# A change to a kernel

A Trainium2 kernel in raw Bass. Each change is traced through the code before it is run; then its result is given, and at the end why.

## The inputs

From the reference program:

~~~python
D_MODEL = 2048
BATCH = 1
SEQ = 256
DEPTH = 2
D_MIX = D_MODEL
RET_HEADS = 4
RET_DIM = D_MIX // 4
RET_HEAD_DIM = RET_DIM // RET_HEADS
RET_CHUNK = 128
ROPE_BASE = 10000.0
HG_HEADS = 4
HG_DIM = D_MIX // 4
HG_HEAD_DIM = HG_DIM // HG_HEADS
HG_CHUNK = 64
M_DIM = D_MIX - RET_DIM - HG_DIM
M_HEAD_DIM = 64
M_HEADS = M_DIM // M_HEAD_DIM
M_GROUPS = 2
M_STATE = 128
M_CONV = 4
M_CHUNK = 128
M_CONV_DIM = M_DIM + 2 * M_GROUPS * M_STATE
D_FF = 4 * D_MODEL
DEEPNORM_ALPHA = (2 * DEPTH) ** 0.25
DEEPNORM_BETA = (8 * DEPTH) ** -0.25
LN_EPS = 1e-5
RMS_EPS = 1e-6
N_ADA = 6
IN_SPLITS = (RET_DIM, RET_DIM, RET_DIM, RET_DIM,
             HG_DIM, HG_DIM, HG_DIM, HG_DIM,
             M_DIM, M_CONV_DIM, M_HEADS)
IN_COLS = 4 * RET_DIM + 4 * HG_DIM + M_DIM + M_CONV_DIM + M_HEADS
kernel_name = "hymba_style_ret_hgrn2_ssd_deepnorm_adaln"
_drawn_inputs = setup_inputs
def setup_inputs(seed: int = 0) -> dict:
    key = jax.random.key(seed)
    ks = jax.random.split(key, 20)
    f32 = jnp.float32
    nrm = lambda k, shp, s: jax.random.normal(k, shp, f32) * s
    dt0 = jnp.exp(jax.random.uniform(ks[12], (DEPTH, M_HEADS), f32, math.log(1e-3), math.log(1e-1)))
    return {
        "x": nrm(ks[0], (BATCH, SEQ, D_MODEL), 1.0),
        "c": nrm(ks[1], (BATCH, D_MODEL), 1.0),
        "positions": jnp.tile(jnp.arange(SEQ, dtype=jnp.int32)[None], (BATCH, 1)),
        "lb_logits": nrm(ks[2], (DEPTH, HG_DIM), 0.1),
        "w_in": nrm(ks[3], (DEPTH, D_MODEL, IN_COLS), D_MODEL ** -0.5),
        "w_out": nrm(ks[4], (DEPTH, D_MIX, D_MODEL), D_MIX ** -0.5 * DEEPNORM_BETA),
        "w_ada": nrm(ks[5], (DEPTH, D_MODEL, N_ADA * D_MODEL), 0.3 * D_MODEL ** -0.5),
        "b_ada": nrm(ks[6], (DEPTH, N_ADA * D_MODEL), 0.02),
        "ln_g": 1.0 + nrm(ks[7], (DEPTH, 2, D_MODEL), 0.02),
        "ln_b": nrm(ks[8], (DEPTH, 2, D_MODEL), 0.02),
        "hg_norm_w": 1.0 + nrm(ks[9], (DEPTH, HG_DIM), 0.02),
        "m_conv_w": nrm(ks[10], (DEPTH, M_CONV, M_CONV_DIM), M_CONV ** -0.5),
        "m_conv_b": nrm(ks[11], (DEPTH, M_CONV_DIM), 0.02),
        "m_dt_bias": dt0 + jnp.log(-jnp.expm1(-dt0)),
        "m_a_log": jnp.log(jax.random.uniform(ks[13], (DEPTH, M_HEADS), f32, 1.0, 16.0)),
        "m_d": 1.0 + nrm(ks[14], (DEPTH, M_HEADS), 0.02),
        "m_norm_w": 1.0 + nrm(ks[15], (DEPTH, M_DIM), 0.02),
        "w1": nrm(ks[16], (DEPTH, D_MODEL, D_FF), D_MODEL ** -0.5),
        "w2": nrm(ks[17], (DEPTH, D_FF, D_MODEL), D_FF ** -0.5 * DEEPNORM_BETA),
    }
def setup_inputs(seed=0):
    import zlib
    import numpy as np
    out = dict(_drawn_inputs(seed))
    spreads = {}
    factors = {'lb_logits': 5.962, 'hg_norm_w': 8.0, 'm_conv_b': 5.687, 'm_d': 8.0, 'm_norm_w': 7.327}
    for name, (base, spread) in spreads.items():
        noise = np.random.default_rng([zlib.crc32(name.encode()), seed]).standard_normal(out[name].shape)
        drawn = base * np.exp(spread * noise) if base else spread * noise
        out[name] = __import__('jax').numpy.asarray(drawn.astype(out[name].dtype))
    for name, factor in factors.items():
        out[name] = (out[name] * factor).astype(out[name].dtype)
    return out
~~~

## The kernel

This version passes the check below. Parts that the changes do not touch are left out, as marked.

~~~python
import math
from contextlib import ExitStack
import numpy as np
import concourse.bass as bass
from concourse import mybir
ALU = mybir.AluOpType
ACT = mybir.ActivationFunctionType
AX = mybir.AxisListType
F32 = mybir.dt.float32
F32R = mybir.dt.float32r
BF16 = mybir.dt.bfloat16
I32 = mybir.dt.int32
ds = bass.ds
P = 128
D = 2048
SEQ = 256
DEPTH = 2
KT = D // P
DFF = 4 * D
IN_COLS = 6672
UW = 1024
RAW_SLOTS, W_SLOTS = 10, 6
PRO_SLOTS = 16
AHEAD = 4
ADA_LAG = 6
NPASS = 25
NUNIT = NPASS * KT
FF0 = 9
TAIL, LAST_TAIL = 4, 6
H_AT = {0: 0, 1: 1, 2: 2, 4: 3, 6: 4, 8: 5, 10: 6, 12: 7}
RES_AT = {4: (0, 0), 5: (0, 1), 7: (1, 0), 8: (1, 1), 10: (2, 0), 11: (2, 1), 14: (3, 0), 15: (3, 1)}
BY_POOL = [[], []]
GROUPS = 4
ALPHA = (2 * DEPTH) ** 0.25
LN_EPS, RMS_EPS = 1e-5, 1e-6
ADA_SEQ = [0, 1, 2, 3, 6, 7, 8, 9, 4, 5, 10, 11, 12, 13, 14, 15, 18, 19, 20, 21, 16, 17, 22, 23]
ADA_POS = {q: s for s, q in enumerate(ADA_SEQ)}
ADA_PLAN = [[(6, 0, 18), (7, 19, 34), (8, 35, 50), (9, 75, 92), (4, 93, 106), (5, 107, 134),
# ... lines 39 to 41 left out
ADA_AT = [{}, {}]
ADA_DUE = [{due: q for q, _, due in plan} for plan in ADA_PLAN]
# ... lines 44 to 48 left out
OUT_ORDER = [4, 5, 6, 7, 0, 1, 2, 3] + list(range(8, 16))
TWO_PI = 2 * math.pi
# ... lines 51 to 53 left out
MAGIC = 1.5 * 2.0 ** 23
K_ID, K_TRI, K_DG = 0, 128, 128 + 384
K_KEEP = K_DG + 1024
K_ML = K_KEEP
K_LM, K_FREQ = K_ML + 9 * 128, K_ML + 9 * 128 + 1024
K_ALL = K_FREQ + 64
T_C, T_HGW, T_CB, T_MNW, T_CW, T_LB, T_LNG, T_LNB = 192, 208, 216, 240, 256, 352, 360, 408
def constants():
# ... lines 62 to 82 left out
    k[:, K_FREQ:K_FREQ + 64] = np.float32(1.0) / (np.float32(10000.0) ** expo)
    return k
def hybrid_trunk(nc, x, c, positions, lb_logits, w_in, w_out, w_ada, b_ada, ln_g, ln_b, hg_norm_w,
                 m_conv_w, m_conv_b, m_dt_bias, m_a_log, m_d, m_norm_w, w1, w2, consts, out):
    with ExitStack() as ctx:
        place = {"at": (nc.sbuf_base + 63) // 64 * 64}
        def sb(name, shape, dt=F32, at=None):
            size = int(np.prod(shape[1:])) * (2 if dt == BF16 else 4)
            if at is None:
                at = place["at"]
                place["at"] += (size + 31) // 32 * 32
            t = nc.alloc_sbuf_tensor_at(name, shape, dt, offset=at)
            return t
        base = place["at"]
        X = sb("X", [P, 2, D])
        DIAG = sb("DIAG", [P, P], at=place["at"])
# ... lines 99 to 105 left out
        RAW = sb("RAW", [P, RAW_SLOTS, UW])
        WL = sb("WL", [P, RAW_SLOTS, UW], F32R, at=raw_at)
        WH = sb("WH", [P, W_SLOTS, UW], F32R)
        ADR = sb("ADR", [P, 2, UW])
        ACC = sb("ACC", [P, UW])
        K = sb("K", [P, K_KEEP])
        MLR = sb("MLR", [P, 9 * P], F32R)
        LM = sb("LM", [P, 8 * P], BF16)
        COS = sb("COS", [P, 2, 64])
        SIN = sb("SIN", [P, 2, 64])
        PT = sb("PT", [P, 456])
        ADA = sb("ADA", [P, DEPTH * 96])
        CT = sb("CT", [P, KT])
        LBT = sb("LBT", [P, DEPTH * 4])
        OML = sb("OML", [P, DEPTH * 4])
        MD = sb("MD", [P, DEPTH * 16])
        DTB = sb("DTB", [16, DEPTH])
        NA = sb("NA", [16, DEPTH])
        SC = sb("SC", [P, 2, KT])
        SH = sb("SH", [P, 2, KT])
        IDR = sb("IDR", [16, 16], F32R)
# ... lines 127 to 135 left out
        BN = sb("BN", [P, 2, 4, 6])
        MV = sb("MV", [P, 2, 2])
        NMR = sb("NMR", [P, 2])
        EPS = sb("EPS", [P, 1])
        RV = sb("RV", [P, 8])
        RR = sb("RR", [P, 8])
        RA = sb("RA", [P, 8])
        SSQ = sb("SSQ", [P, 8])
        DTC = sb("DTC", [P, 2, 2, 16])
        CROSSK = sb("CROSSK", [P, P])
        IDLE = sb("IDLE", [P, 4])
        ACT_IDLE = sb("ACT_IDLE", [P, 1])
        SM = sb("SM", [P, P])
        SX = sb("SX", [P, P])
        w_at = place["at"]
        KB = 1024
        def W(name, kb, shape, dt=F32):
            return sb(name, shape, dt, at=w_at + kb * KB)
        XS = W("XS", 0, [P, 2, 1024])
        QT = W("QT", 8, [P, 4, SEQ])
        KTt = W("KTt", 12, [P, 4, SEQ])
        LF = W("LF", 16, [P, 2, 512])
        LFh = W("LFh", 16, [P, 2, 512], F32R)
        LFl = W("LFl", 4, [P, 2, 512], F32R)
        V = W("V", 20, [P, 2, 512])
        SG = W("SG", 24, [P, 2, 512])
        MS = W("MS", 28, [P, 8, P])
# ... lines 163 to 166 left out
        E, EQ = E2[:, 0], EQ2[:, 0]
        U = sb("U", [P, 8, SEQ], at=t2h_at + 8 * KB)
        CV = sb("CV", [P, 8, SEQ], at=t2l_at + 8 * KB)
        XD = sb("XD", [P, 2, 1024], at=t2h_at + 8 * KB)
        BU = W("BU", 4, [P, 4, SEQ])
        DTR = W("DTR", 1, [16, SEQ])
        BC = W("BC", 8, [P, 4, SEQ])
        CB2 = W("CB2", 12, [P, 4, SEQ])
        SB = W("SB", 12, [P, 2, 384])
        DTW = [sb(f"DTW{i}", [16, SEQ], at=w_at + (28 + i) * KB) for i in range(4)]
        CUM = sb("CUM", [16, SEQ], at=t2l_at + 14 * KB)
        CUMh = sb("CUMh", [16, SEQ], F32R, at=t2h_at)
        CUMl = sb("CUMl", [16, SEQ], F32R, at=t2h_at + 1 * KB)
        DTT = sb("DTT", [16, SEQ], at=t2l_at + 15 * KB)
        MW = sb("MW", [P, 2, 2, 384], at=t2l_at + 8 * KB)
        QK = W("QK", 20, [P, 2, 1024])
# ... lines 183 to 185 left out
        RSG = W("RSG", 12, [P, 2, 512])
        RQT = sb("RQT", [P, 4, SEQ], at=t2h_at + 8 * KB)
        RKT = sb("RKT", [P, 4, SEQ], at=t2h_at + 12 * KB)
        SR = sb("SR", [P, 4, 384], at=t2l_at + 8 * KB)
        RO = W("RO", 28, [P, 2, 512])
        ZS = W("ZS", 20, [P, 2, 1024])
        JUNK = W("JUNK", 24, [P, 8, P])
        TX = W("TX", 0, [P, 4, SEQ])
        TM = {1: W("TM1", 20, [P, 4, SEQ]), 2: W("TM2", 8, [P, 4, SEQ])}
        TM[3] = TM[2]
        HJ = W("HJ", 0, [P, P])
        LNG = W("LNG", 8, [P, D])
        GB = W("GB", 16, [P, D])
        LNB = W("LNB", 24, [P, D])
        Y4 = W("Y4", 0, [P, 4, 512])
        R, SQ = Y4[:, 0:2, :], Y4[:, 2:4, :]
        PACC = [[ACC, W("ACC2", 24, [P, UW])], [W("ACC3", 28, [P, UW]), W("ACC4", 4, [P, UW])]]
        RAW2 = sb("RAW2", [P, PRO_SLOTS - RAW_SLOTS, UW], at=t2h_at)
        ST = W("ST", 0, [P, 4, P])
        CS = W("CS", 3, [KT, P])
        LMs = W("LMs", 8, [P, 1024])
        FREQ = W("FREQ", 12, [P, 64])
        POSI = sb("POSI", [P, 2], I32, at=w_at + 13 * KB)
        POSF = W("POSF", 14, [P, 2])
        ANG = W("ANG", 16, [P, 2, 64])
        RND = W("RND", 17, [P, 2, 64])
        S2 = W("S2", 18, [P, 2, 64])
        E16 = W("E16", 19, [P, KT])
        LX = W("LX", 20, [P, 8])
        LMX = W("LMX", 21, [P, 4])
        AL = W("AL", 22, [16, DEPTH])
        PB = [ctx.enter_context(nc.psum_tensor(f"PB{i}", [P, 512], F32)) for i in range(8)]
        class Signal:
            def __init__(self, name, per=0, first=0):
                self.sem = ctx.enter_context(nc.semaphore(name))
                self.per, self.first = per, first
            def at(self, layer, count):
                return self.first + layer * self.per + count
        raw_in = [Signal(f"raw_in{i}", 0, 16 * 64 // PRO_SLOTS) for i in range(RAW_SLOTS)]
        raw2_in = [Signal(f"raw2_in{i}") for i in range(PRO_SLOTS - RAW_SLOTS)]
        hi_done = Signal("hi_done", NUNIT)
        lo_done = Signal("lo_done", NUNIT - len(BY_POOL[0]))
        lo_pool = Signal("lo_pool", len(BY_POOL[0]))
        unit_done = Signal("unit_done", NUNIT, W_SLOTS)
        set_free = Signal("set_free", 7)
        ada_in = [Signal(f"ada_in{i}", 16 * 96) for i in range(2)]
        ada_mac = Signal("ada_mac", 192, 64 + 2)
        ada_sum = Signal("ada_sum", 12, 4)
        ada_cols = Signal("ada_cols", 12, 4)
        tail = Signal("tail", 6)
        x_ready = Signal("x_ready", 12, 6)
        x_res = Signal("x_res", 2)
        x_out = Signal("x_out")
        xT = Signal("xT", 16)
        hT_hi = Signal("hT_hi", 32)
        hT_tx = Signal("hT_tx", 32)
        hT_ready = Signal("hT_ready", 32)
        cols_set = Signal("cols_set", 2)
        t2_T = Signal("t2_T", 3)
        t2_hi = Signal("t2_hi", 16)
        t2_ready = Signal("t2_ready", 16)
        rs_in = Signal("rs_in", 5)
        rs_act = Signal("rs_act", 5)
        ln_u = Signal("ln_u")
        ln_diag = Signal("ln_diag")
        ln_w = Signal("ln_w")
        rs_out = Signal("rs_out", 3)
        hg_f = Signal("hg_f", 4)
        hg_k = Signal("hg_k", 1)
        hg_lnf = Signal("hg_lnf", 1)
        hg_logT = Signal("hg_logT", 1)
        hg_log = Signal("hg_log", 1)
        hg_lo = Signal("hg_lo", 1)
        hg_x = Signal("hg_x", 8)
        hg_e = Signal("hg_e", 8)
        hg_eq = Signal("hg_eq", 8)
# ... lines 262 to 329 left out
            def __init__(self, eng, sig):
                self.eng, self.sig, self.n = eng, sig, 0
            def __call__(self, ins):
                ins.then_inc(self.sig.sem, 1)
                self.n += 1
                self.eng.wait_ge(self.sig.sem, self.n)
# ... lines 336 to 344 left out
        ident = K[:, K_ID:K_ID + P]
        ones = K[:, K_TRI + P:K_TRI + P + 1]
        ones_all = K[:, K_TRI + P:K_TRI + 2 * P]
        HG_X, HG_X1, HG_S, HG_M = [2, 5, 8, 11], [3, 6, 9, 12], [6, 9, 12, 15], [7, 10, 13, 15]
        HG_O = [(2, 8), (2, 11), (2, 14), (3, 4), (3, 8), (3, 11), (3, 14), (4, 4)]
        CONV = [(3, 4), (3, 5), (3, 7), (3, 8), (3, 10), (3, 11), (3, 13), (3, 14)]
        HG_EARLY = (1, 5)
        M_CUM, M_ARG = [3, 4, 5, 6, 7, 8, 10, 11], [4, 5, 6, 7, 8, 9, 11, 12]
        M_MUL, M_Y = [5, 6, 7, 8, 9, 10, 12, 13], [6, 7, 8, 9, 11, 12, 13, 14]
        def ada_bank(n):
            return 1 if n < 2 * KT else 3
        def width(p):
            return 528 if p == 3 else UW
        def bank(p, b):
            return PB[4 * (p % 2) + b]
        def work(p, b):
            return PB[4 * (1 - p % 2) + b]
        def is_gate(q):
            return q % 12 // 2 in (2, 5)
        def cols_at(layer, q):
            return ADA_POS[12 * layer + q] + 1
        def ada_arrived(a):
            return ada_in[a % 2].sem, 16 * ((a - 64) // 2 + 1)
        def ada_added(a):
            return a + 1 + 2
        def pro_slot(a):
            i = a % PRO_SLOTS
            return (RAW[:, i, :], raw_in[i].sem) if i < RAW_SLOTS else (RAW2[:, i - RAW_SLOTS, :],
                                                                        raw2_in[i - RAW_SLOTS].sem)
        def by_pool(layer, n):
            return n in BY_POOL[layer]
        def lo_ready(layer, n):
            before = sum(u <= n for u in BY_POOL[layer])
            if by_pool(layer, n):
                return lo_pool.sem, lo_pool.at(layer, before)
            return lo_done.sem, lo_done.at(layer, n + 1 - before)
        def raw_slot(layer, n):
            return (layer * NUNIT + n) % RAW_SLOTS
        def raw_landed(layer, n):
            return raw_in[0].first + 16 * ((layer * NUNIT + n) // RAW_SLOTS + 1)
        def wh_slot(layer, n):
            return (layer * NUNIT + n) % W_SLOTS
        def unit_width(n):
            return width(n // KT) if n < FF0 * KT else UW
        def bc(ap, shape):
            return ap.broadcast_to(shape)
        block = ctx.enter_context(nc.Block())
        @block.sync
        def _(sp):
            def ada_load(a):
                q, k = divmod(a, 16)
                if a >= 64 + 2:
                    sp.wait_ge(ada_mac.sem, ada_added(a - 2))
                row, col = ADA_SEQ[q] // 12 * D + k * P, ADA_SEQ[q] % 12 * UW
                sp.dma_start(ADR[:, a % 2, :], w_ada_r[row:row + P, col:col + UW]).then_inc(ada_in[a % 2].sem, 16)
            def raw_load(layer, n, src):
                slot = raw_slot(layer, n)
                if layer == 0 and n < RAW_SLOTS:
                    sp.wait_ge(ada_mac.sem, 2 + 64 - PRO_SLOTS + n + 1)
                else:
                    sp.wait_ge(unit_done.sem, unit_done.at(layer, n + 1) - RAW_SLOTS)
                w = src.shape[1]
                sp.dma_start(RAW[:, slot, 0:w], src).then_inc(raw_in[slot].sem, 16)
# ... lines 408 to 413 left out
            for layer in range(DEPTH):
                for p in range(FF0):
                    for kt in range(KT):
                        n = p * KT + kt
# ... lines 418 to 424 left out
                for g in range(GROUPS):
                    for m in range(4 * KT):
                        s, kt = divmod(m, KT)
                        n = FF0 * KT + g * 64 + m
                        if s < 2:
                            src = w1_r[ds(layer * D + kt * P, P), ds(g * D + s * UW, UW)]
# ... lines 431 to 442 left out
        def _(pool):
# ... lines 444 to 450 left out
            pool.wait_ge(pro_x.sem, 16)
            pool.memset(NMR[:, :], 0.0).then_inc(x_ready.sem, 6)
            pool.wait_ge(ada_mac.sem, 64 + 2)
            for dst, src in ((LMs[:, :], consts[:, K_LM:K_LM + 1024]), (MLR[:, :], consts[:, K_ML:K_LM]),
                             (K[:, K_DG:], consts[:, K_DG:K_KEEP])):
                pool.dma_start(dst, src).then_inc(pro_k.sem, 16)
            def add_y(layer, k, half):
                for b in range(4):
                    r, col = b // 2, half * UW + (b % 2) * 512
                    pool.wait_ge(gated.sem, gated.at(layer, k + b + 1))
                    xc = X[:, r, col:col + 512]
                    pool.tensor_tensor(xc, xc, Y4[:, b, :], ALU.add).then_inc(x_add.sem, 1)
            def load_ln(layer, s):
                pool.dma_start(LNG[:, :], ln_g_r[ds(layer * 2 + s, 1), :].squeeze(0).partition_broadcast(P)
                               ).then_inc(ln_gb_in.sem, 16)
                pool.dma_start(LNB[:, :], ln_b_r[ds(layer * 2 + s, 1), :].squeeze(0).partition_broadcast(P)
                               ).then_inc(ln_gb_in.sem, 16)
            def load_gate_bias(layer, s, half):
                pool.dma_start(GB[:, half * UW:(half + 1) * UW],
                               b_ada[ds(layer, 1), (2 + 3 * s) * D + half * UW:(2 + 3 * s) * D + (half + 1) * UW
                                     ].squeeze(0).partition_broadcast(P)).then_inc(gb_in[half].sem, 16)
            for layer in range(DEPTH):
                for p in range(FF0):
                    for kt in range(KT):
                        at, n = (p, kt), p * KT + kt
# ... lines 476 to 520 left out
        def _(act):
# ... lines 522 to 550 left out
            act.activation(AL[:, :], AL[:, :], ACT.Exp).then_inc(pro_act.sem, 1)
            act.wait_ge(pro_dve.sem, 1)
            act.activation(LX[:, :], LX[:, :], ACT.Exp).then_inc(pro_act.sem, 1)
            act.wait_ge(pro_dve.sem, 2)
            act.activation(SIN[:, :, :], ANG[:, :, :], ACT.Sin).then_inc(pro_act.sem, 1)
            act.activation(S2[:, :, :], ANG[:, :, :], ACT.Sin, scale=0.5).then_inc(pro_act.sem, 1)
            def hi_split(layer, n):
                w, k = unit_width(n), raw_slot(layer, n)
                act.wait_ge(raw_in[k].sem, raw_landed(layer, n))
                act.wait_ge(unit_done.sem, unit_done.at(layer, n + 1) - W_SLOTS)
                act.activation(WH[:, wh_slot(layer, n), 0:w], RAW[:, k, 0:w], ACT.Copy).then_inc(hi_done.sem, 1)
            def t_out(tt_, src, k, dst, hi_sig, scale, bias):
                for j in range(2):
                    s = scale[:, j:j + 1] if scale is not None else 1.0
                    b = bias[:, j:j + 1] if bias is not None else 0.0
                    cols = src[:, j * SEQ:(j + 1) * SEQ]
                    act.activation(tt_[:, (k + j) % 4, :], cols, ACT.Identity, bias=b, scale=s)
                    act.activation(dst[:, j, :], cols, ACT.Identity, bias=b, scale=s).then_inc(hi_sig.sem, 1)
            def h_tiles(layer, s, b):
                if b == 0:
                    act.wait_ge(cols_set.sem, cols_set.at(layer, s + 1))
                act.wait_ge(xT.sem, xT.at(layer, 8 * s + b + 1))
                for j in range(2):
                    kt = 2 * b + j
                    cols = work(s * FF0, b % 4)[:, j * SEQ:(j + 1) * SEQ]
                    bias, scale = SH[:, s, kt:kt + 1], SC[:, s, kt:kt + 1]
                    act.activation(HTh[:, kt, :], cols, ACT.Identity, bias=bias, scale=scale).then_inc(hT_hi.sem, 1)
                    if kt >= 4:
                        act.wait_ge(hT_ready.sem, hT_ready.at(layer, 16 * s + kt - 3))
                    act.activation(TX[:, kt % 4, :], cols, ACT.Identity, bias=bias, scale=scale
                                   ).then_inc(hT_tx.sem, 1)
            def t2_chunk(layer, which, p, banks, kt0, count0, weights=None):
                act.wait_ge(t2_T.sem, t2_T.at(layer, which))
                for i, b in enumerate(banks):
                    kt, k = kt0 + 2 * i, count0 + 2 * i
                    if k >= 6:
                        act.wait_ge(t2_ready.sem, t2_ready.at(layer, k - 2))
                    t_out(TM[which], work(p, b), k, T2h[:, kt:kt + 2, :], t2_hi,
                          None if weights is None else weights[:, 2 * i:2 * i + 2], None)
            def rsqrt(layer, k, cols):
                act.wait_ge(rs_in.sem, rs_in.at(layer, k))
                act.activation(RA[:, 0:cols], RV[:, 0:cols], ACT.Sqrt).then_inc(rs_act.sem, 1)
            def ln_sqrt(count, r0, r1):
                act.wait_ge(rs_in.sem, count)
                act.activation(RA[:, r0:r1], MV[:, r0:r1, 1], ACT.Sqrt, bias=EPS[:, 0:1]).then_inc(rs_act.sem, 1)
            def scale_ln(layer, s):
                act.wait_ge(ln_gb_in.sem, ln_gb_in.at(layer, 32 * (s + 1)))
                act.activation(LNG[:, :], LNG[:, :], ACT.Copy, scale=ALPHA)
                act.activation(LNB[:, :], LNB[:, :], ACT.Copy, scale=ALPHA).then_inc(ln_scaled.sem, 1)
            def next_split(layer, n):
                if n < NUNIT:
                    hi_split(layer, n)
                elif layer + 1 < DEPTH:
                    hi_split(layer + 1, n - NUNIT)
            def layer_norm(layer, s, n):
                for m in range(n - 2, n + 1):
                    next_split(layer, m)
                if 2 * layer + s + 1 < 2 * DEPTH:
                    ln_sqrt(rs_in.at(layer, 4 + s), 0, 2)
                else:
                    for r in range(2):
                        ln_sqrt(rs_in.at(layer, 4 + s + r), r, r + 1)
                if 2 * layer + s + 1 < 2 * DEPTH:
                    h_tiles(layer + s, 1 - s, 0)
                next_split(layer, n + 1)
# ... lines 616 to 644 left out
            def conv_tap3(layer, p, src, dst, first, count):
                act.wait_ge(set_free.sem, set_free.at(layer, p + 1))
                for j in range(count):
                    t = first + j
                    act.activation(dst[:, j, :], src[:, j, :], ACT.Identity, bias=cCB[:, t:t + 1],
                                   scale=cCW[:, 3, t:t + 1]).then_inc(cv_in.sem, 1)
            def hg_out(layer, i, p):
                h, t = divmod(i, 2)
                act.wait_ge(hg_o.sem, hg_o.at(layer, i + 1))
                o = work(p, 2)[:, 0:P]
                act.activation(LF[:, t, h * P:(h + 1) * P], o, ACT.Copy)
                act.activation(HJ[:, :], o, ACT.Square, accum_out=SSQ[:, t * 4 + h:t * 4 + h + 1]
                               ).then_inc(hg_oe.sem, 1)
# ... lines 658 to 663 left out
            for layer in range(DEPTH):
                for p in range(FF0):
                    for kt in range(KT):
                        n = p * KT + kt
                        if W_SLOTS <= n + AHEAD < FF0 * KT + 2:
                            hi_split(layer, n + AHEAD)
                        at = (p, kt)
# ... lines 671 to 777 left out
                        if at == (7, 7):
                            t2_chunk(layer, 3, 7, (0, 1, 2, 3), 8, 8, cMNW)
                layer_norm(layer, 0, FF0 * KT + AHEAD)
                for g in range(GROUPS):
                    def relu_square(s, b):
                        k, kt = g * 8 + 4 * s + b, 8 * s + 2 * b
                        if b == 0:
                            act.wait_ge(unit_done.sem, unit_done.at(layer, KT * (FF0 + g * 4 + s + 1)))
                            act.wait_ge(x_add.sem, x_add.at(layer, 8 + g * 8))
                        if s or b >= 2:
                            act.wait_ge(ff_sq.sem, ff_sq.at(layer, k - 1))
                        act.activation(R[:, b % 2, :], bank(FF0 + s, b)[:, :], ACT.Relu).then_inc(ff_relu.sem, 1)
                        act.wait_ge(ff_relu.sem, ff_relu.at(layer, k + 1))
                        act.activation(T2h[:, kt:kt + 2, :], R[:, b % 2, :], ACT.Square).then_inc(ff_hi.sem, 1)
                    for m in range(4 * KT):
                        s, kt = divmod(m, KT)
                        n = FF0 * KT + g * 64 + m
                        if (g or m + AHEAD >= W_SLOTS) and n + AHEAD < NUNIT + 2:
                            next_split(layer, n + AHEAD)
                        if g == 0 and s == 0 and kt % 2 == 0 and kt < 14:
# ... lines 798 to 804 left out
        def _(dve):
            link = Order(dve, order["dve"])
            tt, ts, stt = dve.tensor_tensor, dve.tensor_scalar, dve.scalar_tensor_tensor
            def ada_mul(a):
                q, k = divmod(a, 16)
                w = ADR[:, a % 2, :]
                dve.wait_ge(*ada_arrived(a))
                if k == 0:
                    dve.wait_ge(ada_sum.sem, q)
                    ins = ts(ACC[:, :], w, CT[:, 0:1], None, ALU.mult)
                else:
                    dve.wait_ge(ada_mac.sem, ada_added(a - 1))
                    ins = stt(ACC[:, :], w, CT[:, k:k + 1], ACC[:, :], ALU.mult, ALU.add)
                ins.then_inc(ada_mac.sem, 1)
            def ada_out(sum_count, col, bank_ap):
                dve.wait_ge(ada_sum.sem, sum_count)
                tt(ADA[:, ds(col, 8)], bank_ap[:, 0:8], PT[:, ds(col, 8)], ALU.add).then_inc(ada_cols.sem, 1)
            def gate_out(q, p):
                layer, s, half = q // 12, q % 12 // 6, q % 2
                dve.wait_ge(ada_sum.sem, ADA_POS[q] + 1)
                dve.wait_ge(gb_in[half].sem, gb_in[half].at(layer, 16 * (s + 1)))
                for h in range(2):
                    gb = GB[:, half * UW + h * 512:half * UW + (h + 1) * 512]
                    ins = stt(gb, work(p, 2 + h)[:, :], 1.0, gb, ALU.add, ALU.add)
                ins.then_inc(ada_cols.sem, 1)
            def conditioning_out(q, p, b):
                if is_gate(q):
                    gate_out(q, p)
                else:
                    ada_out(ADA_POS[q] + 1, q * 8, work(p, b))
            def layer_cols(layer):
                dve.tensor_copy(cHGW[:, :], PT[:, ds(layer * 4 + T_HGW, 4)])
                dve.tensor_copy(cCB[:, :], PT[:, ds(layer * 12 + T_CB, 12)])
                dve.tensor_copy(cMNW[:, :], PT[:, ds(layer * 8 + T_MNW, 8)])
                dve.tensor_copy(cCW[:, :, :], PT[:, ds(layer * 48 + T_CW, 48)])
                dve.tensor_copy(cLB[:, :], LBT[:, ds(layer * 4, 4)])
                dve.tensor_copy(cOML[:, :], OML[:, ds(layer * 4, 4)])
                dve.tensor_copy(cMD[:, :], MD[:, ds(layer * 16, 16)])
                dve.tensor_copy(cDTB[:, :], DTB[:, ds(layer, 1)])
                dve.tensor_copy(cNA[:, :], NA[:, ds(layer, 1)])
# ... lines 845 to 860 left out
            def tables_end():
                dve.wait_ge(pro_act.sem, 5)
                ts(NA[:, :], AL[:, :], -1.0, None, ALU.mult)
                link(tt(LMX[:, :], LX[:, 0:4], LX[:, 4:8], ALU.add))
                link(dve.reciprocal(LMX[:, :], LMX[:, :]))
                dve.memset(LBT[:, 0:4], 0.0)
                link(tt(LBT[:, 4:8], LX[:, 4:8], LMX[:, :], ALU.mult))
                ts(OML[:, :], LBT[:, :], -1.0, 1.0, ALU.mult, ALU.add)
                link(tt(S2[:, :, :], S2[:, :, :], S2[:, :, :], ALU.mult))
                link(ts(COS[:, :, :], S2[:, :, :], -2.0, 1.0, ALU.mult, ALU.add))
# ... lines 871 to 896 left out
            def lo_split(layer, n):
                w, k = unit_width(n), raw_slot(layer, n)
                dve.wait_ge(hi_done.sem, hi_done.at(layer, n + 1))
                tt(WL[:, k, 0:w], RAW[:, k, 0:w], WH[:, wh_slot(layer, n), 0:w].bitcast(F32),
                   ALU.subtract).then_inc(lo_done.sem, 1)
            def t_lo(tt_, hi_sig, hi_count, k, hi, lo, ready):
                dve.wait_ge(hi_sig.sem, hi_count)
                tt(lo, tt_[:, k % 4, :], hi.bitcast(F32), ALU.subtract).then_inc(ready.sem, 1)
            def h_lo(layer, s, b):
                for kt in (2 * b, 2 * b + 1):
                    t_lo(TX, hT_tx, hT_tx.at(layer, 16 * s + kt + 1), kt, HTh[:, kt, :], HTl[:, kt, :], hT_ready)
            def t2_chunk(layer, which, kt0, count0, n):
                for i in range(n):
                    t_lo(TM[which], t2_hi, t2_hi.at(layer, count0 + i + 1), count0 + i, T2h[:, kt0 + i, :],
                         T2l[:, kt0 + i, :], t2_ready)
            def newton(count, var, eps, rr, ra):
                dve.wait_ge(rs_act.sem, count)
                link(dve.reciprocal(rr, ra))
                link(stt(ra, var, eps, rr, ALU.add, ALU.mult))
                link(stt(ra, ra, -0.5, rr, ALU.mult, ALU.mult))
                return stt(rr, ra, 1.5, rr, ALU.add, ALU.mult)
            def rms(layer, k, cols, width_):
                ts(RV[:, 0:cols], SSQ[:, 0:cols], 1.0 / width_, RMS_EPS, ALU.mult, ALU.add).then_inc(rs_in.sem, 1)
                newton(rs_act.at(layer, k), RV[:, 0:cols], 0.0, RR[:, 0:cols], RA[:, 0:cols]).then_inc(rs_out.sem, 1)
            def row_stats(layer, adds):
                dve.wait_ge(x_add.sem, adds)
                for r in range(2):
                    for ch in range(2):
                        dve.bn_stats(BN[:, r, ch, :], X[:, r, ch * 512:(ch + 1) * 512])
# ... lines 926 to 941 left out
            def rstd(count, r0, r1):
                link(newton(count, MV[:, r0:r1, 1], LN_EPS, RR[:, r0:r1], RA[:, r0:r1]))
            def norm(r, c0, c1):
                xc = X[:, r, c0:c1]
                ts(xc, xc, MV[:, r, 0:1], RR[:, r:r + 1], ALU.subtract, ALU.mult).then_inc(x_ready.sem, 1)
            def next_lo(layer, n):
                if n < NUNIT:
                    lo_split(layer, n)
                else:
                    lo_split(layer + 1, n - NUNIT)
# ... lines 952 to 968 left out
                def scaled(r, ch):
                    xc = X[:, r, ch * 512:(ch + 1) * 512]
                    tt(xc, xc, LNG[:, ch * 512:(ch + 1) * 512], ALU.mult).then_inc(ln_u.sem, 1)
                def row_rstd(r):
                    rstd(rs_act.at(layer, 5 + r), r, r + 1)
                    link(stt(NMR[:, r:r + 1], MV[:, r, 0:1], -1.0, RR[:, r:r + 1], ALU.mult, ALU.mult))
                def rest(ch):
                    xc, cols = X[:, 0, ch * 512:(ch + 1) * 512], slice(ch * 512, (ch + 1) * 512)
                    stt(xc, xc, RR[:, 0:1], LNB[:, cols], ALU.mult, ALU.add).then_inc(ln_mul.sem, 1)
                def finish(ch):
                    xc, cols = X[:, 0, ch * 512:(ch + 1) * 512], slice(ch * 512, (ch + 1) * 512)
                    dve.wait_ge(ln_mul.sem, ch + 1)
                    stt(xc, LNG[:, cols], NMR[:, 0:1], xc, ALU.mult, ALU.add).then_inc(x_out.sem, 1)
                def finish_low(ch):
                    xc = X[:, 1, ch * 512:(ch + 1) * 512]
                    dve.wait_ge(ln_w.sem, ch + 1)
                    stt(xc, xc, RR[:, 1:2], work(p, ch)[:, :], ALU.mult, ALU.add).then_inc(x_out.sem, 1)
# ... lines 986 to 1014 left out
            def residual(layer, s, ch, part):
                cols = slice(ch * 512, (ch + 1) * 512)
                xc = X[:, :, cols]
                if part == 0:
                    dve.wait_ge(xT.sem, xT.at(layer, 8 * s + 2 * ch + 2))
                    dve.wait_ge(ln_scaled.sem, 2 * layer + s)
                    link(tt(xc, xc, bc(LNG[:, cols].unsqueeze(1), [P, 2, 512]), ALU.mult))
                else:
                    ins = tt(xc, xc, bc(LNB[:, cols].unsqueeze(1), [P, 2, 512]), ALU.add)
                    if ch == 3:
                        ins.then_inc(x_res.sem, 1)
            def gate_y(layer, p, k, half, passes, gate):
                dve.wait_ge(unit_done.sem, passes)
                dve.wait_ge(ada_cols.sem, cols_at(layer, gate))
                if k:
                    dve.wait_ge(x_add.sem, x_add.at(layer, k))
                for b in range(4):
                    col = half * UW + (b % 2) * 512
                    tt(Y4[:, b, :], bank(p, b)[:, :], GB[:, col:col + 512], ALU.mult).then_inc(gated.sem, 1)
            def sub_layer_cols(layer, s):
                a0, li = layer * 96 + 48 * s, 2 * layer + s - 1
                dve.wait_ge(ada_cols.sem, cols_at(layer, 3 + 6 * s))
                sc, sh, shift = SC[:, s, :], SH[:, s, :], ADA[:, ds(a0, 16)]
                if li < 0:
                    ts(sc, ADA[:, ds(a0 + 16, 16)], 1.0, None, ALU.add)
                    dve.tensor_copy(sh, shift).then_inc(cols_set.sem, 1)
                else:
                    link(ts(sc, ADA[:, ds(a0 + 16, 16)], 1.0, None, ALU.add))
                    link(tt(sh, sc, PT[:, T_LNB + 16 * li:T_LNB + 16 * li + 16], ALU.mult))
                    tt(sh, sh, shift, ALU.add)
                    tt(sc, sc, PT[:, T_LNG + 16 * li:T_LNG + 16 * li + 16], ALU.mult).then_inc(cols_set.sem, 1)
            def conv(layer, src, dst, j, t, last):
                dve.wait_ge(cv_in.sem, cv_in.at(layer, t + 1))
                for tap in (2, 1, 0):
                    sh = 3 - tap
                    ins = stt(dst[:, j, sh:SEQ], src[:, j, 0:SEQ - sh], cCW[:, tap, t:t + 1], dst[:, j, sh:SEQ],
                              ALU.mult, ALU.add)
                    if tap:
                        link(ins)
                if last:
                    ins.then_inc(cv_done.sem, 1)
            def hg_mask(layer, i, p):
                dve.wait_ge(hg_s.sem, hg_s.at(layer, i + 1))
                for b in range(2):
                    ins = tt(MS[:, 4 * b:4 * b + 4, :], work(p, 2 + b)[:, :].rearrange("p (l i) -> p l i", i=P),
                             LM[:, b * 512:(b + 1) * 512].rearrange("p (l i) -> p l i", i=P), ALU.mult)
                ins.then_inc(hg_ms.sem, 1)
                dve.wait_ge(hg_ms.sem, hg_ms.at(layer, i + 1))
                if i:
                    dve.wait_ge(hg_o.sem, hg_o.at(layer, i))
                link(tt(MS[:, 0:4, :], MS[:, 0:4, :], MS[:, 4:8, :], ALU.add))
                link(tt(MS[:, 0:2, :], MS[:, 0:2, :], MS[:, 2:4, :], ALU.add))
                tt(SM[:, :], MS[:, 0, :], MS[:, 1, :], ALU.add).then_inc(hg_sm.sem, 1)
# ... lines 1068 to 1075 left out
            for layer in range(DEPTH):
                for p in range(FF0):
                    for kt in range(KT):
                        n = p * KT + kt
                        at = (p, kt)
                        if (layer or n + AHEAD >= W_SLOTS) and n + AHEAD < FF0 * KT + 2:
                            lo_split(layer, n + AHEAD)
                        if p == 0 and kt % 2 == 0 and kt < 14:
# ... lines 1084 to 1243 left out
                        if at == (8, 8):
                            row_stats(layer, x_add.at(layer, 4))
                layer_norm(layer, 0, 8, 4, unit_done.at(layer, KT * FF0), 5, FF0 * KT + AHEAD)
                for g in range(GROUPS):
                    for m in range(4 * KT):
                        s, kt = divmod(m, KT)
                        n = FF0 * KT + g * 64 + m
                        if n + AHEAD < (NUNIT + 2 if layer + 1 < DEPTH else NUNIT):
                            next_lo(layer, n + AHEAD)
# ... lines 1253 to 1261 left out
                        if n - 2 in ADA_DUE[layer]:
                            q = ADA_DUE[layer][n - 2]
                            conditioning_out(q, FF0 + s, 3)
                        for a in ADA_AT[layer].get(n, ()):
                            ada_mul(a)
                        if s in (1, 2) and 1 <= kt <= 4:
                            b = kt - 1
                            dve.wait_ge(ff_relu.sem, ff_relu.at(layer, g * 8 + 4 * (s - 1) + b + 1))
                            if s == 2 or b >= 2:
                                dve.wait_ge(ff_ready.sem, ff_ready.at(layer, g * 8 + 4 * (s - 1) + b - 1))
                            stt(SQ[:, b % 2, :], bank(FF0 + s - 1, b)[:, :], 0.0, R[:, b % 2, :], ALU.max, ALU.mult
                                ).then_inc(ff_sq.sem, 1)
                        if s in (1, 2) and 2 <= kt <= 5:
# ... lines 1275 to 1280 left out
                        if m == 1:
                            if g > 0:
                                gate_y(layer, FF0 + 3, g * 8 + 4, 1, unit_done.at(layer, KT * (g * 4 + FF0)), 11)
                        if m == 49:
                            gate_y(layer, FF0 + 2, g * 8 + 8, 0, unit_done.at(layer, KT * (g * 4 + FF0 + 3)), 10)
                        if m == 58:
                            if g > GROUPS - 2:
                                row_stats(layer, x_add.at(layer, 36))
                if layer + 1 < DEPTH:
                    layer_norm(layer, 1, FF0 + 3, 36, unit_done.at(layer, KT * NPASS), 11, NUNIT + AHEAD)
                else:
                    last_layer_norm(layer, FF0 + 3, 36, unit_done.at(layer, KT * NPASS), 11)
        @block.tensor
        def _(pe):
            mm, tr = pe.matmul, pe.transpose
            def ada_sums(mac_count, bank_ap):
                pe.wait_ge(ada_mac.sem, mac_count)
                for i in range(8):
                    ins = mm(bank_ap[:, i:i + 1], ACC[:, i * P:(i + 1) * P], ones, start=True, stop=True)
                ins.then_inc(ada_sum.sem, 1)
            def gate_sums(mac_count, p):
                pe.wait_ge(ada_mac.sem, mac_count)
                for h in range(2):
                    ins = mm(work(p, 2 + h)[:, :], ones_all, ACC[:, h * 512:(h + 1) * 512], start=True, stop=True)
                ins.then_inc(ada_sum.sem, 1)
            def conditioning_sums(q, p, b):
                if is_gate(q):
                    gate_sums(16 * (ADA_POS[q] + 1) + 2, p)
                else:
                    ada_sums(16 * (ADA_POS[q] + 1) + 2, work(p, b))
            pe.wait_ge(pro_c.sem, 16 * 2)
            tr(PB[0][:, 0:KT], CS[:, :], ident[0:KT, 0:KT]).then_inc(pro_cT.sem, 1)
            pe.wait_ge(pro_st.sem, 16 * 10)
            for j, rows in enumerate((P, P, 104, 96)):
                at = min(j * P, T_LNG)
                ins = tr(PB[1][:, at:at + rows], ST[0:rows, j, :], ident[0:rows, 0:rows])
            ins.then_inc(pro_T.sem, 1)
            def x_transpose(layer, s, b):
                if b >= 4:
                    pe.wait_ge(hT_tx.sem, hT_tx.at(layer, 16 * s + 2 * (b - 4) + 2))
                for r in range(2):
                    pe.wait_ge(x_ready.sem, x_ready.at(layer, 6 * s + (r + 1 if b == 0 else 4 if b < 4 else 6)) - 6)
                    for j in range(2):
                        kt = 2 * b + j
                        ins = tr(work(s * FF0, b % 4)[:, j * SEQ + r * P:j * SEQ + (r + 1) * P],
                                 X[:, r, kt * P:(kt + 1) * P], ident)
                ins.then_inc(xT.sem, 1)
            for q in range(4):
                if q:
                    pe.wait_ge(ada_cols.sem, q)
                else:
                    pe.wait_ge(pro_in.sem, 16 * 6)
                if q == 3:
                    pe.wait_ge(ada_mac.sem, 60 + 2)
                    for b in range(4):
                        x_transpose(0, 0, b)
                pe.wait_ge(ada_mac.sem, 16 * (q + 1) + 2)
                for i in range(8):
                    cols = slice(i * P, (i + 1) * P)
                    even, odd = PACC[q % 2]
                    ins = mm(PB[3][:, i:i + 1], even[:, cols], ones, start=True, stop=q == 3)
                    if q < 3:
                        ins = mm(PB[3][:, i:i + 1], odd[:, cols], ones, start=False, stop=True)
                ins.then_inc(ada_sum.sem, 1)
            def first_unit(layer, s, n, p, kt, first, last):
                pe.wait_ge(*lo_ready(layer, n))
                slot = (wh_slot(layer, n), raw_slot(layer, n))
                for i, (a, w) in enumerate(((HTh, WH), (HTh, WL), (HTl, WH))):
# ... lines 1349 to 1427 left out
            def hg_output(layer, i, p):
                h, t = divmod(i, 2)
                cols = slice(h * P, (h + 1) * P)
                pe.wait_ge(hg_sm.sem, hg_sm.at(layer, i + 1))
                o = work(p, 2)[:, 0:P]
                ins = mm(o, SM[:, :], V[:, t, cols], start=True, stop=(t == 0))
                if t == 1:
                    pe.wait_ge(hg_sx.sem, hg_sx.at(layer, (i + 1) // 2))
                    ins = mm(o, SX[:, :], V[:, 0, cols], start=False, stop=True)
                ins.then_inc(hg_o.sem, 1)
            def rows_to_t2(src, bank_of, n):
                for j in range(n):
                    for r in range(2):
                        ins = tr(bank_of(j // 2)[:, (j % 2) * SEQ + r * P:(j % 2) * SEQ + (r + 1) * P],
                                 src[:, r, j * P:(j + 1) * P], ident)
                ins.then_inc(t2_T.sem, 1)
            for layer in range(DEPTH):
                for p in range(FF0):
                    kind = "bc" if p == 3 else "cols" if p in (0, 2) else "rows"
                    if p == 1:
                        pe.wait_ge(hT_tx.sem, hT_tx.at(layer, 16))
                    if p >= 2:
                        pe.wait_ge(set_free.sem, set_free.at(layer, p - 1))
# ... lines 1451 to 1465 left out
                    for kt in range(KT):
                        n = p * KT + kt
                        at = (p, kt)
                        if n - 3 in ADA_DUE[layer]:
                            pe.wait_ge(ada_cols.sem, ADA_POS[ADA_DUE[layer][n - 3]] + 1)
                        if p == 0 and kt in H_AT and (layer or H_AT[kt] >= 4):
                            x_transpose(layer, 0, H_AT[kt])
                        if at == (1, 8):
                            pe.wait_ge(hg_lnf.sem, hg_lnf.at(layer, 1))
                            for h in range(4):
                                for t in range(2):
                                    ins = tr(work(1, t)[:, h * P:(h + 1) * P], E[:, 2 * h + t, :], ident)
                            ins.then_inc(hg_logT.sem, 1)
                        if p in (2, 3) and kt in HG_X:
# ... lines 1480 to 1491 left out
                        if at == (4, 8):
                            pe.wait_ge(cv_act.sem, cv_act.at(layer, 1))
                            pe.wait_ge(hg_oe.sem, hg_oe.at(layer, 8))
                            for r in range(2):
                                for j in range(8):
                                    ins = tr(work(4, 2 * r + j // 4)[:, (j % 4) * P:(j % 4 + 1) * P],
                                             U[:, j, r * P:(r + 1) * P], ident)
                                ins.then_inc(xs_T.sem, 1)
# ... lines 1500 to 1552 left out
                        if at == (6, 3):
                            pe.wait_ge(set_free.sem, set_free.at(layer, 6))
                            pe.wait_ge(r_rot.sem, r_rot.at(layer, 2))
                            for w in range(2):
                                for h in range(4):
                                    for t in range(2):
                                        c0 = w * 512 + h * P
                                        ins = tr(work(6, 2 * w + h // 2)[:, (h % 2) * SEQ + t * P:
                                                                         (h % 2) * SEQ + (t + 1) * P],
                                                 QK[:, t, c0:c0 + P], ident)
# ... lines 1563 to 1591 left out
                        if p == 0:
                            first_unit(layer, 0, n, p, kt, kt == 0, kt == KT - 1)
                        elif p < 8 or kt < KT - TAIL:
                            unit(layer, n, n, p, lk, left, kind, kt == 0, kt == KT - 1)
                        elif kt == KT - 1:
# ... lines 1597 to 1610 left out
                for g in range(GROUPS):
                    for m in range(4 * KT):
                        s, kt = divmod(m, KT)
                        p = FF0 + s
                        if kt == 0:
                            if s == 0:
# ... lines 1617 to 1621 left out
                            if s == 1:
                                pe.wait_ge(hT_tx.sem, hT_tx.at(layer, 32))
                        if g == 0 and s == 0 and kt in H_AT:
                            x_transpose(layer, 1, H_AT[kt])
# ... lines 1626 to 1629 left out
                        if g == 0 and s == 0:
                            first_unit(layer, 1, FF0 * KT + m, p, kt, kt == 0, kt == KT - 1)
                        elif g < GROUPS - 1 or m < 64 - ends:
                            unit(layer, g * 64 + FF0 * KT + m, m, p, kt, left, "cols" if s < 2 else "rows",
                                 kt == 0, kt == KT - 1)
                        elif m == 63:
                            last_units(layer, 1, range(NUNIT - ends, NUNIT), p, range(KT - ends, KT))
                        n = FF0 * KT + g * 64 + m
                        if n in ADA_DUE[layer]:
                            if s == 0:
# ... lines 1640 to 1651 left out
            for ch in range(4):
                mm(work(FF0 + 3, ch)[:, :], ident, LNB[:, ch * 512:(ch + 1) * 512], start=True, stop=False)
            pe.wait_ge(ln_diag.sem, 1)
            for ch in range(4):
                mm(work(FF0 + 3, ch)[:, :], DIAG[:, :], LNG[:, ch * 512:(ch + 1) * 512], start=False, stop=True
                   ).then_inc(ln_w.sem, 1)
_INS = ["x", "c", "positions", "lb_logits", "w_in", "w_out", "w_ada", "b_ada", "ln_g", "ln_b", "hg_norm_w",
        "m_conv_w", "m_conv_b", "m_dt_bias", "m_a_log", "m_d", "m_norm_w", "w1", "w2"]
def kernel(**inputs):
# ... lines 1661 to 1665 left out
    for name in _INS + ["consts"]:
        a = constants() if name == "consts" else np.ascontiguousarray(inputs[name])
        arrays[f"in_{name}"] = a
        args.append(nc.dram_tensor(f"in_{name}", a.shape, mybir.dt.from_np(a.dtype), kind="ExternalInput").ap())
    args.append(nc.dram_tensor("out_0", (1, SEQ, D), F32, kind="ExternalOutput").ap())
# ... lines 1671 to 1674 left out
~~~

## The check

Each version is built for the chip and then run in the instruction-level simulator with its race detector on. The run must end, and the outputs must be finite and agree with the reference within bounds. A version can fail by a data race, a semaphore race, a deadlock, NaN or inf, wrong values, a read of memory that it has not written, or a refusal by the build. The simulator fills memory that was never written with NaN and refuses most reads of bytes that still belong to an earlier tile.

## Change 1, to the kernel above

~~~diff
--- before.py
+++ after.py
@@ -237,6 +237,7 @@
         x_res = Signal("x_res", 2)
         x_out = Signal("x_out")
         xT = Signal("xT", 16)
+        xT_first = Signal("xT_first", 2)
         hT_hi = Signal("hT_hi", 32)
         hT_tx = Signal("hT_tx", 32)
         hT_ready = Signal("hT_ready", 32)
@@ -569,8 +570,11 @@
             def h_tiles(layer, s, b):
                 if b == 0:
                     act.wait_ge(cols_set.sem, cols_set.at(layer, s + 1))
-                act.wait_ge(xT.sem, xT.at(layer, 8 * s + b + 1))
+                if b == 0:
+                    act.wait_ge(xT_first.sem, xT_first.at(layer, s + 1))
                 for j in range(2):
+                    if b or j:
+                        act.wait_ge(xT.sem, xT.at(layer, 8 * s + b + 1))
                     kt = 2 * b + j
                     cols = work(s * FF0, b % 4)[:, j * SEQ:(j + 1) * SEQ]
                     bias, scale = SH[:, s, kt:kt + 1], SC[:, s, kt:kt + 1]
@@ -1318,12 +1322,14 @@
             def x_transpose(layer, s, b):
                 if b >= 4:
                     pe.wait_ge(hT_tx.sem, hT_tx.at(layer, 16 * s + 2 * (b - 4) + 2))
-                for r in range(2):
-                    pe.wait_ge(x_ready.sem, x_ready.at(layer, 6 * s + (r + 1 if b == 0 else 4 if b < 4 else 6)) - 6)
-                    for j in range(2):
+                pe.wait_ge(x_ready.sem, x_ready.at(layer, 6 * s + (2 if b == 0 else 4 if b < 4 else 6)) - 6)
+                for j in range(2):
+                    for r in range(2):
                         kt = 2 * b + j
                         ins = tr(work(s * FF0, b % 4)[:, j * SEQ + r * P:j * SEQ + (r + 1) * P],
                                  X[:, r, kt * P:(kt + 1) * P], ident)
+                    if b == 0 and j == 0:
+                        ins.then_inc(xT_first.sem, 1)
                 ins.then_inc(xT.sem, 1)
             for q in range(4):
                 if q:
~~~

### Trace

1. Hunks in order.
 - Hunk 1: a new semaphore `xT_first = Signal("xT_first", 2)`, so `at(layer, count)` is `2*layer + count`.
 - Hunk 2, `h_tiles` on ScalarE: for `b == 0` the wait on `xT` before the loop becomes a wait on `xT_first.at(layer, s + 1)`. The wait on `xT.at(layer, 8*s + b + 1)` moves inside the `j` loop under `if b or j`. Touched: bank `work(s * FF0, 0)`, column halves 0:256 and 256:512, `HTh`, `TX`.
 - Hunk 3, `x_transpose` on TensorE: the `r`/`j` loops swap, the `x_ready` wait is hoisted out of the `r` loop, and for `b == 0`, `j == 0` the last transpose increments `xT_first`. Touched: the same bank, `X`, `x_ready`, `xT`.

2. Hunk 1, counts. Is each `xT_first` value met by exactly one event? `x_transpose(.., b=0)` runs for layer 0, s 0 in the prologue at `q == 3`. The later call is skipped by `(layer or H_AT[kt] >= 4)`, so it does not repeat. Then come layer 0, s 1 at `g == 0 and s == 0`, `H_AT[0] = 0`; layer 1, s 0 at p 0, kt 0; and layer 1, s 1. The increments reach 1, 2, 3, 4. The waits are `at(0,1)=1`, `at(0,2)=2`, `at(1,1)=3`, `at(1,2)=4`. They match, and only TensorE increments.

3. Hunk 3, the instruction carrying the increment. With `j` outside, the order is (j0,r0), (j0,r1), (j1,r0), (j1,r1). After `j == 0` the variable `ins` is (j0,r1), which takes `xT_first`; after the loop it is (j1,r1), which takes `xT`. These are two distinct instructions, each with one increment. The Trainium skill's TensorE page states that MATMULs complete in program order, so `xT_first` means both `r` blocks of columns 0:256 are written, and `xT` means all 512 columns.

4. Hunk 3, the hoisted wait. Does any transpose now read `X` too early? For `b == 0` the old waits were `6*s + 1` for r 0 and `6*s + 2` for r 1; now `6*s + 2` precedes both. For b 1 to 3 the wait is 4, for b 4 to 7 it is 6, as before and once instead of twice. At layer 0, s 0, b 0 the value is `6 + 0 + 2 - 6 = 2`, met by the memset's increment of 6. At layer 0, s 1 it is `6 + 8 - 6 = 8`, at layer 1, s 0 `6 + 12 + 2 - 6 = 14`. Every wait is at least as strong as the one it replaces. The issue of r 0 is later by one `x_ready` step, but the step it waits for is one that the old code also needed for r 1 before anything else, so no new wait cycle arises.

5. Accumulation bits. Could the transposes for j 1 damage the finished half? The Trainium skill's PSUM page says a first-matmul flag clears the bits over the bank, not the data. Columns 0:256 keep their values while 256:512 are written. Values in the first half stay right on that ground.

6. Hunk 2, first trip, b 0. ScalarE waits `cols_set`, then `xT_first`. At j 0 it skips `xT` and issues:
 `act.activation(HTh[:, kt, :], cols, ...)` and `act.activation(TX[:, kt % 4, :], cols, ...)` with `cols = work(s * FF0, 0)[:, 0:256]`.
 At j 1 it waits `xT.at(layer, 8*s + 1)` and reads 256:512, written by then. No element is read before its writer finishes. For b 1 to 7 the `xT` wait precedes both `j`, the same threshold as before.

7. Deadlock. Does TensorE wait for ScalarE between its two increments? In `x_transpose` only `b >= 4` waits on `hT_tx`, and that comes ahead of the loops. For b 0 nothing blocks between (j0,r1) and (j1,r0). ScalarE's in-loop `xT` wait is thus always satisfied eventually; no cycle.

8. Hunk 2 against hunk 3, what runs together. After `xT_first`, TensorE still has (j1,r0) and (j1,r1) to write into `work(s * FF0, 0)[:, 256:512]`. ScalarE may at that time read `[:, 0:256]` of the same tensor. Which bank is it? `work(p, b)` is `PB[4 * (1 - p % 2) + b]`: for s 0 it is `PB[4]`, for s 1 (`p = 9`) it is `PB[0]`. Each `PB[i]` is `[P, 512]` F32, 2 KiB per partition, one whole bank. Both accesses cover all 128 partitions, hence all four quadrants. Disjoint columns do not help: the Trainium skill's PSUM page gives a collision for two engines on one bank and quadrant at the same time, naming TensorE writes against ScalarE reads at disjoint columns, and says the hardware neither arbitrates nor stalls.

9. Does some other wait order that pair at layer 0, s 0? ScalarE first waits `cols_set.at(0, 1)`. `sub_layer_cols` waits `ada_cols` at `cols_at(layer, 3)`, which is `ADA_POS[3] + 1 = 4`. The fourth `ada_cols` follows the fourth `ada_sum`, and TensorE issues that sum after all four `x_transpose(0, 0, b)` in the `q == 3` trip. So at layer 0, s 0 the j 1 transposes have finished before ScalarE's first read. This instance closes through `cols_set`.

10. The same question at layer 0, s 1. `h_tiles(layer + s, 1 - s, 0)` in `layer_norm(layer, 0, ..)` gives `h_tiles(0, 1, 0)`. It waits `cols_set.at(0, 2)`, whose source waits `cols_at(0, 9)`: `ADA_SEQ` holds 9 at index 7, so the value is 8. That is a conditioning column, which has no tie to the transposes of s 1. The transposes are issued from the `g == 0, s == 0, kt == 0` place, after `x_ready` reaches 8. The remaining gate for ScalarE is `xT_first >= 2`, raised by (j0,r1). From there TensorE's (j1,r0), (j1,r1) on `PB[0][:, 256:512]` and ScalarE's two activations on `PB[0][:, 0:256]` have no semaphore between them. In the old code `xT.at(0, 9)` stood in front of the first read and came from the last transpose of the bank; that ordering is what was removed.

11. Could the first activation land after (j1,r1) by accident of time? Both follow the same increment: TensorE issues its next transposes back to back, while ScalarE starts once its wait passes. Nothing but latency separates them, and a latency is not an order. The pair returns at layer 1, s 0 on `PB[4]` and layer 1, s 1 on `PB[0]`.

12. Remaining places. `residual` on VectorE waits `xT.at(layer, 8*s + 2*ch + 2)`, the end of whole banks, and its write of `X` comes after all transposes counted there. `h_lo` follows `hT_tx`, whose increments stay in `kt` order. The later `b >= 4` bank reuse still waits `hT_tx` at `16*s + 2*(b-4) + 2`, which covers both halves. Parts of `layer_norm`, `first_unit` and `last_units` are left out and do not bear on the pair in step 10.

13. Weighing. Counts, values and progress close in steps 2 to 7. The open item is the unordered TensorE write and ScalarE read of one PSUM bank, first met at layer 0, s 1 on `PB[0]`. The expected outcome is that the race check reports a PSUM bank conflict there. The doubt is whether the detector works by bank or by byte, since the columns are disjoint.

Verdict before the run: it fails with a data race (chance of passing: 14 in 100).

### Result

The version failed with a data race.

~~~text
PsumBankConflict: PSUM bank conflict (core 0): Activation READ(PB0) and the earlier PE WRITE(PB0) both use PSUM bank 0, partitions 0-31, and nothing orders them: the earlier instruction is PE instruction #2601 and engine Activation is only synchronized with PE instructions through #2599.
Prior Instruction I-13721 :  PE Matmult out=[dt.float32@PB0_set+384:[[512, 128], [1, 128]]] in=[dt.float32@K_60_set:[[1536, 128], [1, 128]], dt.float32@X_49_set+2176:[[4096, 128], [1, 128]]] start_tensor_calc=True stop_tensor_calc=True is_transpose=True tile_size=(128, 128) tile_position=(0, 0)  update:S[xT]++1
Current Instruction I-3571 : ACT Activation wait:S[xT_first]>=2 out=[dt.float32r@HTh_51_set:[[4096, 128], [1, 256]]] in=[dt.float32@PB0_set:[[512, 128], [1, 256]], dt.float32@SH_74_set+16:[[32, 128], [1, 1]], dt.float32@SC_73_set+16:[[32, 128], [1, 1]], 0] func=ActivationFunctionType.Identity  update:S[hT_hi]++1
~~~

## Trying a fix

Step 10 found it. ScalarE's activation with `S[xT_first]>=2` reads `PB0`; PE's #2601, updating `xT`, writes it at column 128 of the tile's second half (`+384`). Only #2599 is ordered. TensorE must wait for both first-half reads; in the prologue `cols_set` already separates them.

~~~diff
--- before.py
+++ after.py
@@ -1331,4 +1331,6 @@
                     if b == 0 and j == 0:
                         ins.then_inc(xT_first.sem, 1)
+                        if layer or s:
+                            pe.wait_ge(hT_tx.sem, hT_tx.at(layer, 16 * s + 1))
                 ins.then_inc(xT.sem, 1)
             for q in range(4):
~~~

ScalarE still begins on `xT_first`; its `TX` activation, behind the `HTh` one, raises `hT_tx` to the awaited count before the second half is written. The new risk is a cycle: that activation needs `cols_set`, whose columns come from earlier sums. The prologue, whose sum follows the transposes, is exempt. `first_unit` likely needed the same tile anyway, so left-out lines in `layer_norm` leave only a modest doubt. Chance of passing: 88 in 100.

The patched version passed the check.

The run confirms that the added wait removes the conflict and closes no cycle; the patched version was not run on a chip. It cures the fault: ScalarE still starts on `xT_first`, but outside the prologue TensorE holds the second-half transposes until both first-half reads are done, which gives up their overlap. The reasons given for the prologue exemption and against a cycle through `cols_set` rest partly on left-out lines; the passing run agrees with both.

## Why change 1 failed

The deciding rule is the one that step 8 cites: two engines must not access one bank and quadrant at the same time, even at disjoint columns. In the passing kernel, `act.wait_ge(xT.sem, xT.at(layer, 8 * s + b + 1))` stood before the first read and covered the whole bank.

A chip would be harmed if the accesses overlap: such overlaps were measured to raise `PSUM_COLLISION`, end with status 1004 and mostly give wrong read data. This pair was not run on a chip.

The trace in hindsight. The forecast was right, and by the true cause. Step 8 decided it, naming one bank shared by disjoint columns; step 10 placed the first instance at layer 0, s 1 on PB0. Both hold. The result settles the doubt in step 13: the check goes by bank and partitions, not by byte. Step 9's claim that the fourth `ada_cols` follows the fourth `ada_sum` in the prologue rests on left-out lines; the patched version, which adds no wait at layer 0, s 0 and passes, agrees with it. The instances in layer 1 (step 11) are likely but were never reported, since the check of the failing version stopped at the first, and the patched version orders them too.

To carry over. When a wait for a whole PSUM bank is split so that a reader starts on the first half, check whether TensorE still writes the other half of that bank and quadrant: disjoint columns give no protection. Where no other wait orders the two, as `cols_set` does in the prologue, the later writes need another bank or quadrant or a wait for the reads, or the reader's wait for the whole bank must stay.
